# A change to a kernel

A Trainium2 kernel in raw Bass for eight cores. Each change is traced through the code before it is run; then its result is given, and at the end why.

## The inputs

From the reference program:

~~~python
D_MODEL = 1024
BATCH = 8
SEQ = 2048
DEPTH = 2
DEC_BATCH = 128
DEC_SEQ = 4
PAST_LEN = 16384
PAGE_SIZE = 128
EXPAND = 2
D_MIX = EXPAND * D_MODEL
D_A = D_MIX // 2
D_B = D_MIX - D_A
N_HEADS_A = 8
HEAD_DIM_A = D_A // N_HEADS_A
N_HEADS_B = 8
CONV_A_W = 31
CONV_B_W = 3
D_IN = 3 * D_A + 4 * D_B
RMS_EPS = 1e-6
LN_EPS = 1e-5
kernel_name = "hybrid_conformer_shortconv_decode_step"
def setup_inputs(seed: int = 0) -> dict:
    key = jax.random.key(seed)
    ks = jax.random.split(key, 14)
    f32 = jnp.float32
    x_prompt = jax.random.normal(ks[0], (BATCH, SEQ, D_MODEL), f32)
    x_sample = jax.random.normal(ks[1], (DEC_BATCH, DEC_SEQ, D_MODEL), f32)
    state_conv_a = 0.5 * jax.random.normal(ks[2], (DEPTH, DEC_BATCH, CONV_A_W - 1, D_A), f32)
    state_conv_b = 0.5 * jax.random.normal(ks[3], (DEPTH, DEC_BATCH, CONV_B_W - 1, D_B), f32)
    norm_g = 1.0 + 0.02 * jax.random.normal(ks[4], (DEPTH, D_MODEL), f32)
    w_in = jax.random.normal(ks[5], (DEPTH, D_MODEL, D_IN), f32) * D_MODEL ** -0.5
    conv_a_w = jax.random.normal(ks[6], (DEPTH, CONV_A_W, D_A), f32) * CONV_A_W ** -0.5
    conv_a_b = 0.01 * jax.random.normal(ks[7], (DEPTH, D_A), f32)
    ln_a_g = 1.0 + 0.02 * jax.random.normal(ks[8], (DEPTH, D_A), f32)
    ln_a_b = 0.01 * jax.random.normal(ks[9], (DEPTH, D_A), f32)
    conv_b_w = jax.random.normal(ks[10], (DEPTH, CONV_B_W, D_B), f32) * CONV_B_W ** -0.5
    w_out = jax.random.normal(ks[11], (DEPTH, D_MIX, D_MODEL), f32) * D_MIX ** -0.5
    final_g = 1.0 + 0.02 * jax.random.normal(ks[12], (D_MODEL,), f32)
    return {"x_prompt": x_prompt, "x_sample": x_sample,
            "state_conv_a": state_conv_a, "state_conv_b": state_conv_b,
            "norm_g": norm_g, "w_in": w_in, "conv_a_w": conv_a_w, "conv_a_b": conv_a_b,
            "ln_a_g": ln_a_g, "ln_a_b": ln_a_b, "conv_b_w": conv_b_w, "w_out": w_out,
            "final_g": final_g}
~~~

## The kernel

This version passes the check below. Parts that the changes do not touch are left out, as marked.

~~~python
from contextlib import ExitStack
import numpy as np
import concourse.bass as bass
import concourse.mybir as mybir
from concourse.bass_utils import run_bass_kernel_spmd
F32 = mybir.dt.float32
BF16 = mybir.dt.bfloat16
AF = mybir.ActivationFunctionType
ALU = mybir.AluOpType
N_CORES = 8
D = 1024
DEPTH = 2
SEQ = 2048
NS = 16
DS = 4
NSD = NS * DS
T = SEQ + NSD
KC = 8
WA = 31
WB = 3
RMS_EPS = 1e-6
LN_EPS = 1e-5
BLOCKS = [(0, 424), (424, 424), (848, 424), (1272, 424), (1696, 416)]
NB = len(BLOCKS)
BW = 424
NPL = SEQ - BLOCKS[-1][0]
# ... lines 27 to 39 stand in the diff
class Res:
    __slots__ = ("name", "w", "r")
    def __init__(self, name):
        self.name = name
        self.w = None
        self.r = []
class Op:
    __slots__ = ("eng", "fn", "deps", "idx", "sig", "cnt", "chan", "name")
class Prog:
    ENGS = ("pe", "act", "dve", "pool", "sp")
    def __init__(self):
        self.ops = {e: [] for e in self.ENGS}
        self.chan_ops = {}
    def op(self, eng, fn, reads=(), writes=(), chan=None, name="", relaxed=()):
        if not RELAX_INPLACE:
            relaxed = ()
        o = Op()
        o.eng, o.fn, o.chan, o.name = eng, fn, chan, name
        o.sig = False
        o.cnt = 0
        o.idx = len(self.ops[eng])
        deps = set()
        for r in reads:
            if r.w is not None and not (r in relaxed and r.w.eng == eng and r.w.chan is None):
                deps.add(r.w)
        for w in writes:
            rel = w in relaxed
            if w.w is not None and not (rel and w.w.eng == eng and w.w.chan is None):
                deps.add(w.w)
            for x in w.r:
                if not (rel and x.eng == eng and x.chan is None):
                    deps.add(x)
        deps.discard(o)
        keep = []
        for d in deps:
            if d.chan is None and chan is None and d.eng == eng:
                if eng == "pe":
                    continue
                if o.idx - d.idx > K_SAME:
                    continue
            keep.append(d)
            d.sig = True
        o.deps = keep
        for r in reads:
            r.r.append(o)
        for w in writes:
            w.w = o
            w.r = []
        self.ops[eng].append(o)
        if chan is not None:
            self.chan_ops.setdefault(chan, []).append(o)
        return o
    def emit(self, nc, block, sems, chan_sems, final_waits):
# ... lines 93 to 104 left out
        def run(eng_name):
            def body(e):
                waited = {}
                for o in self.ops[eng_name]:
                    need = {}
                    for d in o.deps:
                        s = chan_sems[d.chan] if d.chan is not None else sems[d.eng]
# ... lines 112 to 117 left out
                    ins = o.fn(e)
                    if o.chan is not None:
                        ins.then_inc(chan_sems[o.chan], 16)
                    elif o.sig:
                        ins.then_inc(sems[eng_name], 1)
                if eng_name == "sp":
                    for ch in final_waits:
                        e.wait_ge(chan_sems[ch], chan_total[ch])
            return body
        block.tensor(run("pe"))
        block.scalar(run("act"))
        block.vector(run("dve"))
        block.gpsimd(run("pool"))
        block.sync(run("sp"))
def build_nc():
    nc = bass.Bass("TRN2", target_bir_lowering=False)
    P = Prog()
    es = ExitStack()
    def din(name, shape, dt=F32):
        return nc.dram_tensor(name, list(shape), dt, kind="ExternalInput").ap()
    def dout(name, shape, dt=F32):
        return nc.dram_tensor(name, list(shape), dt, kind="ExternalOutput").ap()
    xT = din("xT", [128, KC, T])
    w_in_r = din("w_in_r", [DEPTH, 56, 128, 1024])
    w_out_r = din("w_out_r", [DEPTH, 16, 128, 1024])
# ... lines 143 to 149 stand in the diff
    y_fm = dout("y_fm", [128, KC, T])
    oa_p = dout("oa_p", [128, DEPTH, 8, WA - 1])
    ob_p = dout("ob_p", [128, DEPTH, 8, WB - 1])
    oa_copy = dout("oa_copy", [DEPTH, NS, WA - 1 - DS, D])
    oa_new = dout("oa_new", [128, DEPTH, 8, NSD])
    ob_new = dout("ob_new", [128, DEPTH, 8, NSD])
    def sb(name, shape, dt):
        return es.enter_context(nc.sbuf_tensor(name, list(shape), dt))
# ... lines 158 to 182 stand in the diff
    ones_v = sb("ones_v", [128, 128], BF16)
    ones_n = sb("ones_n", [128, 128], BF16)
    vecs = sb("vecs_sb", [128, 72], F32)
    cbias = sb("cbias", [128, 16], F32)
    cw_a = sb("cw_a_sb", [128, DEPTH, 8, 4 * NG], F32)
    cw_b = sb("cw_b_sb", [128, DEPTH, 8, WB], F32)
    psum = es.enter_context(nc.psum_tensor("ps", [128, 8, 512], F32))
    R = Res
    x_r = [[R(f"x{k}_{b}") for b in range(NB)] for k in range(KC)]
    h_r = [[R(f"h{k}_{b}") for b in range(NB)] for k in range(KC)]
    y_r = [[R(f"y{k}_{b}") for b in range(NB)] for k in range(4)]
# ... lines 194 to 203 stand in the diff
    d2_r = [R("d20"), R("d21")]
    cb_r = [R("cb0"), R("cb1")]
    th_r = [R(f"th{i}") for i in range(NTH)]
    sz_r = [R(f"sz{i}") for i in range(NSZ)]
    rstd_r = [R("rstd0"), R("rstd1")]
    tt_r = [R("tt0"), R("tt1")]
    acc_r = [R("acc0"), R("acc1")]
    oa_r = [R(f"oa{j}") for j in range(8)]
    ob_r = [R(f"ob{j}") for j in range(8)]
    hista_r, histb_r = R("hista"), R("histb")
    vecs_r, cmat_r, cwa_r, cwb_r = R("vecs"), R("cmat"), R("cwa"), R("cwb")
    ones_r = R("ones")
    cbias_r = R("cbias")
    bank_r = [R(f"bank{i}") for i in range(8)]
    class Rot:
        def __init__(self, ids):
            self.ids = list(ids)
            self.i = 0
        def next(self):
# ... lines 223 to 235 stand in the diff
        return name
    ch_c = [chan(f"const{i}") for i in range(5)]
    ch_x = [[chan(f"x{b}_{q}") for q in range(4)] for b in range(NB)]
# ... lines 239 to 245 stand in the diff
    ch_copy = chan("copy")
    def bank(i, n):
        return psum[:, i, 0:n]
    for b, (c0, n) in enumerate(BLOCKS):
        for q in range(4):
            P.op("sp", (lambda e, c0=c0, n=n, q=q: e.dma_start(out=x_sb[:, 2 * q:2 * q + 2, c0:c0 + n], in_=xT[:, 2 * q:2 * q + 2, c0:c0 + n])),
                 writes=[x_r[2 * q][b], x_r[2 * q + 1][b]], chan=ch_x[b][q])
    P.op("act", lambda e: e.dma_start(out=vecs[:], in_=vecs_d), writes=[vecs_r], chan=ch_c[0])
# ... lines 254 to 266 stand in the diff
            for j in range(4 * half, 4 * half + 4):
                for c in (8 + j, j, 16 + j):
                    wseq.append(w_in_r[l, c])
            for kk in range(4):
                wseq.append(w_out_r[l, 4 * half + kk])
        for half in range(2):
            for j in range(4 * half, 4 * half + 4):
                for c in (48 + j, 24 + j, 32 + j, 40 + j):
                    wseq.append(w_in_r[l, c])
            for kk in range(4):
                wseq.append(w_out_r[l, 8 + 4 * half + kk])
    wstate = {"loaded": 0, "next": 0}
    def w_prefetch(upto):
        while wstate["loaded"] < min(upto, len(wseq)):
# ... lines 281 to 287 stand in the diff
        wstate["next"] += k
        w_prefetch(start + NW)
        return [(start + i) % NW for i in range(k)]
    def mm_group(bk, n, pairs, reads):
        def fn(e):
            ins = None
            for i, (l_, r_) in enumerate(pairs):
# ... lines 295 to 307 stand in the diff
                out=sq[:, s, :, 0:n], in_=x_sb[:, 2 * kp:2 * kp + 2, c0:c0 + n], func=AF.Square)),
                reads=[x_r[2 * kp][b], x_r[2 * kp + 1][b]], writes=[sq_r[s]])
            def fn(e, s=s, kp=kp):
                ins = None
                for i in range(2):
                    ins = e.matmul(bank(bk, n), lhsT=ones_s[:], rhs=sq[:, s, i, 0:n],
# ... lines 314 to 333 stand in the diff
                    tile_ap, tres = th_t[:, oi, 0:n], th_r[oi]
                else:
# ... lines 336 to 348 stand in the diff
                pairs = [(wsl[:, slots[kk], m * 128:(m + 1) * 128], y_sb[:, kk, c0:c0 + n]) for kk in range(4)]
                mm_group(bk, n, pairs, reads=[w_r[s] for s in slots] + [y_r[kk][b] for kk in range(4)])
# ... lines 351 to 384 stand in the diff
                for q in range(4):
# ... lines 386 to 428 stand in the diff
        cbc = cbias[:, s["l"] * 8 + s["j"]:s["l"] * 8 + s["j"] + 1]
        P.op("dve", (lambda e: e.scalar_tensor_tensor(out=tt_t[:, it, 0:n], in0=bank(bd, n), scalar=cbc, in1=rstd_t[:, t, 0:n],
                                                      op0=ALU.add, op1=ALU.mult)),
             reads=[bank_r[bd], rstd_r[t], cbias_r], writes=[tt_r[it]])
    def st_silu(s):
        n, it, o = BLOCKS[s["b"]][1], s["tt"], s["l"] * 8 + s["j"]
        gcol, bcol = vecs[:, 32 + o:33 + o], vecs[:, 48 + o:49 + o]
        P.op("act", (lambda e: e.activation(out=tt_t[:, it, 0:n], in_=tt_t[:, it, 0:n], func=AF.Silu, scale=gcol, bias=bcol)),
             reads=[tt_r[it], vecs_r], writes=[tt_r[it]])
    def st_y(s):
        b, it, isz = s["b"], s["tt"], s["sz"]
        c0, n = BLOCKS[b]
# ... lines 441 to 490 stand in the diff
                op0=ALU.add, op1=ALU.mult)),
                reads=[bank_r[bv], th_r[ith]], writes=[oa_r[j]])
        rp = rot_rep.next()
        rn = npr + 4 * (NG - 1)
        for q in range(4):
            def fn(e, q=q):
                u = ubuf[32 * q:32 * q + 32, c0:c0 + rn]
                src = bass.AP(u.tensor, u.offset, [list(u.ap[0]), [1, 4], [1, rn]])
# ... lines 499 to 520 stand in the diff
        P.op("sp", (lambda e: e.dma_start(out=oa_new[:, l], in_=oa_t[:, :, WA - 1:])), reads=oa_r, chan=ch_oa)
    def b_hist(l, j):
        P.op("dve", (lambda e: e.tensor_copy(vbuf[:, VS:VS + (WB - 1) * NS], histb[:, l, j, :])),
             reads=[histb_r], writes=[vh_r])
    def b_step(l, j, b, slots):
        c0, n = BLOCKS[b]
        jj = j % 4
        last = b == NB - 1
        npr = NPL if last else n
        s_zb, s_gb, s_gc, s_hb = slots
        bzb = pool_all.next()
        proj(s_zb, b, bzb)
        if b == 0:
            b_hist(l, j)
        isz = rot_sz.next()
        P.op("act", (lambda e: e.activation(out=sz_t[:, isz, 0:n], in_=bank(bzb, n), func=AF.Silu)),
             reads=[bank_r[bzb]], writes=[sz_r[isz]])
        bgb = pool_all.next()
        proj(s_gb, b, bgb)
        P.op("dve", (lambda e: e.tensor_tensor(out=sz_t[:, isz, 0:n], in0=bank(bgb, n), in1=sz_t[:, isz, 0:n], op=ALU.mult)),
             reads=[bank_r[bgb], sz_r[isz]], writes=[sz_r[isz]])
        bgc = pool_all.next()
        proj(s_gc, b, bgc)
        igc = rot_th.next()
        P.op("act", (lambda e: e.activation(out=th_t[:, igc, 0:n], in_=bank(bgc, n), func=AF.Copy)),
             reads=[bank_r[bgc]], writes=[th_r[igc]])
        bhb = pool_all.next()
        proj(s_hb, b, bhb)
        P.op("dve", (lambda e: e.tensor_tensor(out=vbuf[:, VH + c0:VH + c0 + npr], in0=bank(bhb, npr), in1=th_t[:, igc, 0:npr], op=ALU.mult)),
             reads=[bank_r[bhb], th_r[igc]], writes=[v_r[b]])
        if last:
            P.op("dve", (lambda e: e.tensor_tensor(out=vbuf[:, VS + (WB - 1) * NS:VW], in0=psum[:, bhb, npr:n], in1=th_t[:, igc, npr:n], op=ALU.mult)),
                 reads=[bank_r[bhb], th_r[igc]], writes=[vs_r])
            P.op("dve", (lambda e: e.tensor_tensor(out=ob_t[:, j, :], in0=psum[:, bhb, npr - (WB - 1):n], in1=th_t[:, igc, npr - (WB - 1):n], op=ALU.mult)),
                 reads=[bank_r[bhb], th_r[igc]], writes=[ob_r[j]])
        parts = [(0, npr, lambda k: vbuf[:, c0 + k:c0 + k + npr], [v_r[b], (v_r[b - 1] if b else vpad_r)])]
        if last:
            parts.append((npr, n, lambda k: vbuf[:, VS + NS * k:VS + NS * k + NSD], [vs_r, vh_r]))
        iac = rot_acc.next()
        for a0, a1, vsl, creads in parts:
            for k in range(WB):
                wcol = cw_b[:, l, j, k:k + 1]
                if k == 0:
                    P.op("dve", (lambda e, a0=a0, a1=a1, vsl=vsl, wcol=wcol: e.tensor_scalar_mul(out=acc[:, iac, a0:a1], in0=vsl(0), scalar1=wcol)),
                         reads=creads + [cwb_r], writes=[acc_r[iac]])
                else:
                    P.op("dve", (lambda e, a0=a0, a1=a1, vsl=vsl, wcol=wcol, k=k: e.scalar_tensor_tensor(
                        out=acc[:, iac, a0:a1], in0=vsl(k), scalar=wcol, in1=acc[:, iac, a0:a1], op0=ALU.mult, op1=ALU.add)),
                        reads=creads + [cwb_r, acc_r[iac]], writes=[acc_r[iac]])
        P.op("dve", (lambda e: e.tensor_tensor(out=y_sb[:, jj, c0:c0 + n], in0=acc[:, iac, 0:n], in1=sz_t[:, isz, 0:n], op=ALU.mult)),
             reads=[acc_r[iac], sz_r[isz]], writes=[y_r[jj][b]])
    def b_finish(l):
# ... lines 573 to 625 stand in the diff
        sem_ctx[e] = es.enter_context(nc.semaphore(f"s_{e}"))
    chan_sems = {c: es.enter_context(nc.semaphore(f"c_{c}")) for c in chans}
    block = es.enter_context(nc.Block())
    P.emit(nc, block, sem_ctx, chan_sems, final_waits)
    es.close()
    return nc
_NC_CACHE = {}
def _get_nc():
    if "nc" not in _NC_CACHE:
        _NC_CACHE["nc"] = build_nc()
    return _NC_CACHE["nc"]
def _prep_shared(norm_g, w_in, conv_a_w, conv_a_b, ln_a_g, ln_a_b, conv_b_w, w_out, final_g):
    f = np.float32
    w_in_r = np.ascontiguousarray(
        np.asarray(w_in, f).reshape(DEPTH, KC, 128, 56, 128).transpose(0, 3, 2, 1, 4)).reshape(DEPTH, 56, 128, 1024)
    w_out_r = np.ascontiguousarray(np.asarray(w_out, f).reshape(DEPTH, 16, 128, 1024))
    wpad = np.concatenate([np.zeros((DEPTH, 1, D), f), np.asarray(conv_a_w, f)], axis=1)
    cw_a = np.ascontiguousarray(
        wpad.reshape(DEPTH, NG, 4, 8, 4, 32).transpose(5, 2, 0, 3, 1, 4)).reshape(128, DEPTH, 8, 4 * NG)
    cw_b = np.ascontiguousarray(np.asarray(conv_b_w, f).reshape(DEPTH, WB, 8, 128).transpose(3, 0, 2, 1))
    def pv(v):
        return np.asarray(v, f).reshape(-1, 8, 128).transpose(2, 0, 1).reshape(128, -1)
    vecs = np.ascontiguousarray(np.concatenate(
        [pv(norm_g), pv(conv_a_b), pv(ln_a_g), pv(ln_a_b), pv(np.asarray(final_g, f)[None])], axis=1))
    cmat = np.zeros((128, 160), f)
    cmat[:, 0:128] = np.eye(128, dtype=f) - f(1.0 / 128)
    cmat[:, 128:160] = 0.5 * np.repeat(np.eye(32, dtype=f), 4, axis=0)
    return dict(w_in_r=w_in_r, w_out_r=w_out_r, cw_a=cw_a, cw_b=cw_b, vecs=vecs, cmat=cmat)
def kernel(x_prompt, x_sample, state_conv_a, state_conv_b, norm_g, w_in, conv_a_w, conv_a_b,
           ln_a_g, ln_a_b, conv_b_w, w_out, final_g):
    f = np.float32
    nc = _get_nc()
    shared = _prep_shared(norm_g, w_in, conv_a_w, conv_a_b, ln_a_g, ln_a_b, conv_b_w, w_out, final_g)
    x_prompt = np.asarray(x_prompt, f)
    x_sample = np.asarray(x_sample, f)
    state_conv_a = np.asarray(state_conv_a, f)
    state_conv_b = np.asarray(state_conv_b, f)
    in_maps = []
    for c in range(N_CORES):
        xs = x_sample[NS * c:NS * (c + 1)].transpose(1, 0, 2).reshape(NS * DS, D)
        xt = np.concatenate([x_prompt[c], xs], axis=0)
# ... lines 667 to 673 stand in the diff
        in_maps.append(m)
    res = run_bass_kernel_spmd(nc, in_maps, core_ids=list(range(N_CORES)))
    y_prompt = np.empty((N_CORES, SEQ, D), f)
    y_sample = np.empty((N_CORES * NS, DS, D), f)
    na_p = np.empty((DEPTH, N_CORES, WA - 1, D), f)
    nb_p = np.empty((DEPTH, N_CORES, WB - 1, D), f)
    na_s = np.empty((DEPTH, N_CORES * NS, WA - 1, D), f)
    nb_s = np.empty((DEPTH, N_CORES * NS, WB - 1, D), f)
    for c in range(N_CORES):
        r = res.results[c]
        yfm = np.asarray(r["y_fm"], f)
        ytm = yfm.transpose(2, 1, 0).reshape(T, D)
        y_prompt[c] = ytm[:SEQ]
        y_sample[NS * c:NS * (c + 1)] = ytm[SEQ:].reshape(DS, NS, D).transpose(1, 0, 2)
        oap = np.asarray(r["oa_p"], f)
        na_p[:, c] = oap.transpose(1, 3, 2, 0).reshape(DEPTH, WA - 1, D)
        obp = np.asarray(r["ob_p"], f)
        nb_p[:, c] = obp.transpose(1, 3, 2, 0).reshape(DEPTH, WB - 1, D)
        na_s[:, NS * c:NS * (c + 1), :WA - 1 - DS] = np.asarray(r["oa_copy"], f)
        oan = np.asarray(r["oa_new"], f).reshape(128, DEPTH, 8, DS, NS)
        na_s[:, NS * c:NS * (c + 1), WA - 1 - DS:] = oan.transpose(1, 4, 3, 2, 0).reshape(DEPTH, NS, DS, D)
# ... lines 695 to 697 left out
~~~

## The check

Each version is built for the chip and then run in the instruction-level simulator with its race detector on. The run must end, and the outputs must be finite and agree with the reference within bounds. A version can fail by a data race, a semaphore race, a deadlock, NaN or inf, wrong values, a read of memory that it has not written, or a refusal by the build. The simulator fills memory that was never written with NaN and refuses most reads of bytes that still belong to an earlier tile.

## Change 1, to the kernel above

~~~diff
--- before.py
+++ after.py
@@ -27,13 +27,12 @@
 NW = 9
 UP = 31
 UHN = (WA - 1) * NS
-USW = NS * (WA + DS)
+USW = NS * (WA - 1 + DS)
 NG = 8
 RW = BW + 4 * (NG - 1)
-RSW = NSD * NG
-NR = 3
-VH = 2
-VS = VH + SEQ
+NR = 4
+VH = UP
+VS = UP + SEQ
 VW = VS + NS * (WB - 1 + DS)
 K_SAME = 3
 RELAX_INPLACE = False
@@ -143,7 +142,7 @@
     cw_a_d = din("cw_a", [128, DEPTH, 8, 4 * NG])
     cw_b_d = din("cw_b", [128, DEPTH, 8, WB])
     vecs_d = din("vecs", [128, 72])
-    hist_a_d = din("hist_a", [128, DEPTH, 8, UHN])
+    hist_a_d = din("hist_a", [128, DEPTH, 8, UHN + WA])
     hist_b_d = din("hist_b", [128, DEPTH, 8, (WB - 1) * NS])
     sa_orig = din("sa_orig", [DEPTH, NS, WA - 1, D])
     cmat_d = din("cmat", [128, 160])
@@ -158,25 +157,29 @@
     x_sb = sb("x_sb", [128, KC, T], F32)
     h_sb = sb("h_sb", [128, KC, T], BF16)
     y_sb = sb("y_sb", [128, 4, T], BF16)
-    ubuf = sb("ubuf", [128, UP + SEQ], BF16)
+    ubuf = sb("ubuf", [128, VW], BF16)
+    vbuf = ubuf
     usam = sb("usam", [128, USW], BF16)
     rep = sb("rep", [128, NR, 4, RW], BF16)
-    reps = sb("reps", [128, 4, RSW], BF16)
-    vbuf = sb("vbuf", [128, VW], BF16)
     wsl = sb("wsl", [128, NW, 1024], BF16)
     wc = sb("wc", [128, 2, 4 * NG, 32], BF16)
     sq = sb("sq", [128, 2, 2, BW], BF16)
     d2 = sb("d2", [128, 2, BW], BF16)
     cb = sb("cb", [128, 2, BW], BF16)
-    NTH, NSZ = 2, 5
+    NTH, NSZ, NRR = 2, 6, 2
     th_t = sb("th_t", [128, NTH, BW], F32)
     sz_t = sb("sz_t", [128, NSZ, BW], F32)
     rstd_t = sb("rstd_t", [128, 2, BW], F32)
     tt_t = sb("tt_t", [128, 2, BW], F32)
-    acc = sb("acc", [128, 2, BW], F32)
+    acc_f = sb("acc", [128, 32 * WA], F32)
+    acc = acc_f[:, 0:2 * BW].rearrange("p (a n) -> p a n", a=2)
+    prod = acc_f[:, 0:32 * WA].rearrange("p (n k) -> p n k", k=WA)
+    cbs = sb("cbs", [128, NSD], BF16)
+    rr_t = sb("rr_t", [128, NRR, BW], F32)
+    cmat16 = sb("cmat16", [128, 128], BF16)
     oa_t = sb("oa_t", [128, 8, WA - 1 + NSD], F32)
     ob_t = sb("ob_t", [128, 8, WB - 1 + NSD], F32)
-    hista = sb("hista", [128, UHN], F32)
+    hista = sb("hista", [128, UHN + WA], F32)
     histb = sb("histb", [128, DEPTH, 8, (WB - 1) * NS], F32)
     cmat = sb("cmat_sb", [128, 160], F32)
     ones_s = sb("ones_s", [128, 128], BF16)
@@ -194,10 +197,11 @@
     u_r = [R(f"u{b}") for b in range(NB)]
     us_r, uh_r = R("usam"), R("uhist")
     rep_r = [R(f"rep{i}") for i in range(NR)]
-    reps_r = R("reps")
-    v_r = [R(f"v{b}") for b in range(NB)]
+    v_r = u_r
+    cbs_r, cm16_r = R("cbs"), R("cm16")
+    rr_r = [R(f"rr{i}") for i in range(NRR)]
     vs_r, vh_r = R("vsam"), R("vhist")
-    pad_r, vpad_r = R("pad"), R("vpad")
+    pad_r = vpad_r = R("pad")
     w_r = [R(f"w{i}") for i in range(NW)]
     wc_r = [R("wc0"), R("wc1")]
     sq_r = [R("sq0"), R("sq1")]
@@ -223,13 +227,11 @@
             v = self.ids[self.i % len(self.ids)]
             self.i += 1
             return v
-    pool_a = Rot([0, 1, 2])
-    pool_c = Rot([5, 6, 7])
+    pool_o = Rot(range(4))
     pool_all = Rot(range(8))
-    VARB = 3
     rot_th, rot_sz, rot_sq = Rot(range(NTH)), Rot(range(NSZ)), Rot(range(2))
     rot_d2, rot_cb, rot_acc, rot_rep = Rot(range(2)), Rot(range(2)), Rot(range(2)), Rot(range(NR))
-    rot_rs, rot_tt = Rot(range(2)), Rot(range(2))
+    rot_rr, rot_tt = Rot(range(NRR)), Rot(range(2))
     chans = []
     def chan(name):
         chans.append(name)
@@ -239,7 +241,6 @@
     ch_w = [chan(f"w{i}") for i in range(NW)]
     ch_hista = chan("hista")
     ch_rep = [chan(f"rep{i}") for i in range(NR)]
-    ch_reps = chan("reps")
     ch_out = [chan(f"out{i}") for i in range(NTH + NSZ)]
     ch_oa = chan("oa")
     ch_ob = chan("ob")
@@ -254,13 +255,10 @@
     P.op("act", lambda e: e.dma_start(out=cmat[:], in_=cmat_d), writes=[cmat_r], chan=ch_c[1])
     P.op("act", lambda e: e.dma_start(out=cw_a[:], in_=cw_a_d), writes=[cwa_r], chan=ch_c[2])
     P.op("act", lambda e: e.dma_start(out=cw_b[:], in_=cw_b_d), writes=[cwb_r], chan=ch_c[3])
-    P.op("act", lambda e: e.dma_start(out=histb[:], in_=hist_b_d), writes=[histb_r], chan=ch_c[4])
     P.op("dve", lambda e: e.memset(ones_s[:], 1.0 / D), writes=[ones_r])
     P.op("dve", lambda e: e.memset(ones_v[:], 1.0 / 128), writes=[ones_r])
     P.op("dve", lambda e: e.memset(ones_n[:], -1.0 / 128), writes=[ones_r])
     P.op("dve", lambda e: e.memset(ubuf[:, 0:UP], 0.0), writes=[pad_r])
-    P.op("dve", lambda e: e.memset(usam[:, 0:NS], 0.0), writes=[pad_r])
-    P.op("dve", lambda e: e.memset(vbuf[:, 0:VH], 0.0), writes=[vpad_r])
     wseq = []
     for l in range(DEPTH):
         for half in range(2):
@@ -281,7 +279,7 @@
             i = wstate["loaded"]
             s = i % NW
             P.op("pool", (lambda e, i=i, s=s: e.dma_start(out=wsl[:, s, :], in_=wseq[i])),
-                 writes=[w_r[s]], chan=ch_w[s], name=f"wload{i}")
+                 reads=([x_r[7][3 if i < 6 else 4]] if 3 <= i < NW else []), writes=[w_r[s]], chan=ch_w[s], name=f"wload{i}")
             wstate["loaded"] += 1
     def w_get_batch(k):
         start = wstate["next"]
@@ -295,13 +293,18 @@
                 ins = e.matmul(bank(bk, n), lhsT=l_, rhs=r_, start=(i == 0), stop=(i == len(pairs) - 1))
             return ins
         P.op("pe", fn, reads=reads, writes=[bank_r[bk]])
-    def proj(slot, b, bk):
+    def proj(slot, b, bk, by_k=False):
         c0, n = BLOCKS[b]
+        if by_k:
+            for k in range(KC):
+                P.op("pe", (lambda e, k=k: e.matmul(bank(bk, n), lhsT=wsl[:, slot, k * 128:(k + 1) * 128], rhs=h_sb[:, k, c0:c0 + n],
+                                                    start=(k == 0), stop=(k == KC - 1))),
+                     reads=[w_r[slot], h_r[k][b]], writes=[bank_r[bk]])
+            return
         mm_group(bk, n, [(wsl[:, slot, k * 128:(k + 1) * 128], h_sb[:, k, c0:c0 + n]) for k in range(KC)],
                  reads=[w_r[slot]] + [h_r[k][b] for k in range(KC)])
-    def rms_stats(b, pl):
+    def rms_stats(b, bk):
         c0, n = BLOCKS[b]
-        bk = pl.next()
         for kp in range(4):
             s = rot_sq.next()
             P.op("act", (lambda e, s=s, kp=kp: e.activation(
@@ -314,20 +317,20 @@
                                    start=(kp == 0 and i == 0), stop=(kp == 3 and i == 1))
                 return ins
             P.op("pe", fn, reads=[sq_r[s], ones_r], writes=[bank_r[bk]])
-        rs = rot_rs.next()
-        P.op("act", (lambda e: e.activation(out=rstd_t[:, rs, 0:n], in_=bank(bk, n), func=AF.Ln, bias=RMS_EPS)),
-             reads=[bank_r[bk]], writes=[rstd_r[rs]])
-        P.op("act", (lambda e: e.activation(out=rstd_t[:, rs, 0:n], in_=rstd_t[:, rs, 0:n], func=AF.Exp, scale=-0.5)),
-             reads=[rstd_r[rs]], writes=[rstd_r[rs]])
+        rs = rot_rr.next()
+        P.op("act", (lambda e: e.activation(out=rr_t[:, rs, 0:n], in_=bank(bk, n), func=AF.Ln, bias=RMS_EPS)),
+             reads=[bank_r[bk]], writes=[rr_r[rs]])
+        P.op("act", (lambda e: e.activation(out=rr_t[:, rs, 0:n], in_=rr_t[:, rs, 0:n], func=AF.Exp, scale=-0.5)),
+             reads=[rr_r[rs]], writes=[rr_r[rs]])
         return rs
-    def rms_apply(gcol0, b, rs, final=False):
+    def rms_apply(gcol0, b, rs, final=False, ks=range(KC)):
         c0, n = BLOCKS[b]
-        for k in range(KC):
+        for k in ks:
             if not final:
                 P.op("dve", (lambda e, k=k: e.scalar_tensor_tensor(
                     out=h_sb[:, k, c0:c0 + n], in0=x_sb[:, k, c0:c0 + n], scalar=vecs[:, gcol0 + k:gcol0 + k + 1],
-                    in1=rstd_t[:, rs, 0:n], op0=ALU.mult, op1=ALU.mult)),
-                    reads=[x_r[k][b], rstd_r[rs], vecs_r], writes=[h_r[k][b]])
+                    in1=rr_t[:, rs, 0:n], op0=ALU.mult, op1=ALU.mult)),
+                    reads=[x_r[k][b], rr_r[rs], vecs_r], writes=[h_r[k][b]])
             else:
                 oi = (b * KC + k) % (NTH + NSZ)
                 if oi < NTH:
@@ -336,13 +339,12 @@
                     tile_ap, tres = sz_t[:, oi - NTH, 0:n], sz_r[oi - NTH]
                 P.op("dve", (lambda e, k=k, tile_ap=tile_ap: e.scalar_tensor_tensor(
                     out=tile_ap, in0=x_sb[:, k, c0:c0 + n], scalar=vecs[:, gcol0 + k:gcol0 + k + 1],
-                    in1=rstd_t[:, rs, 0:n], op0=ALU.mult, op1=ALU.mult)),
-                    reads=[x_r[k][b], rstd_r[rs], vecs_r], writes=[tres])
+                    in1=rr_t[:, rs, 0:n], op0=ALU.mult, op1=ALU.mult)),
+                    reads=[x_r[k][b], rr_r[rs], vecs_r], writes=[tres])
                 P.op("sp", (lambda e, k=k, tile_ap=tile_ap: e.dma_start(out=y_fm[:, k, c0:c0 + n], in_=tile_ap)),
                      reads=[tres], chan=ch_out[oi])
-    def out_round(pl, hook=None, after=None):
+    def out_round(pl, hook=None):
         slots = w_get_batch(4)
-        rs_of = {}
         for b, (c0, n) in enumerate(BLOCKS):
             for m in range(KC):
                 bk = pl.next()
@@ -351,34 +353,35 @@
                 P.op("dve", (lambda e, bk=bk, m=m, c0=c0, n=n: e.tensor_tensor(
                     out=x_sb[:, m, c0:c0 + n], in0=x_sb[:, m, c0:c0 + n], in1=bank(bk, n), op=ALU.add)),
                     reads=[bank_r[bk], x_r[m][b]], writes=[x_r[m][b]])
-                if hook is not None and m % 2 == 1:
-                    hook()
-                if after is not None and m == 3 and b >= 2:
-                    after[1](b - 2, rs_of[b - 2])
-            if after is not None and b >= 1:
-                rs_of[b - 1] = after[0](b - 1)
-        if after is not None:
-            after[1](NB - 2, rs_of[NB - 2])
-            rs_of[NB - 1] = after[0](NB - 1)
-            after[1](NB - 1, rs_of[NB - 1])
+                if hook is not None:
+                    hook(b, m)
     def a_head_prep(l, j):
         s = j % 2
         P.op("dve", (lambda e: e.tensor_tensor(
             out=wc[:, s, :, :], in0=cmat[:, 128:160].unsqueeze(1).broadcast_to([128, 4 * NG, 32]),
             in1=cw_a[:, l, j, :].unsqueeze(2).broadcast_to([128, 4 * NG, 32]), op=ALU.mult)),
             reads=[cmat_r, cwa_r], writes=[wc_r[s]])
+    def a_hist_load(l, j):
+        P.op("sp", (lambda e: e.dma_start(out=hista[:], in_=hist_a_d[:, l, j])), writes=[hista_r], chan=ch_hista)
     def a_hist(l, j):
-        P.op("sp", (lambda e: e.dma_start(out=hista[:], in_=hist_a_d[:, l, j])), writes=[hista_r], chan=ch_hista)
-        P.op("dve", (lambda e: e.tensor_scalar_mul(out=usam[:, NS:NS + UHN], in0=hista[:], scalar1=2.0)),
+        P.op("dve", (lambda e: e.tensor_scalar_mul(out=usam[:, 0:UHN], in0=hista[:, 0:UHN], scalar1=2.0)),
              reads=[hista_r], writes=[uh_r])
-    q_conv, q_mean, q_var, q_tt, q_silu, q_y = [], [], [], [], [], []
+    def a_samp(hf):
+        t0 = 32 * hf
+        def win(e):
+            u = usam[:, t0:t0 + 32]
+            return bass.AP(u.tensor, u.offset, [list(u.ap[0]), [1, 32], [NS, WA]])
+        P.op("dve", (lambda e: e.scalar_tensor_tensor(
+            out=prod[:, :, :], in0=win(e), scalar=0.5, in1=hista[:, UHN:UHN + WA].unsqueeze(1).broadcast_to([128, 32, WA]),
+            op0=ALU.mult, op1=ALU.mult)),
+            reads=[us_r, uh_r, hista_r], writes=acc_r)
+        P.op("dve", (lambda e: e.tensor_reduce(out=cbs[:, t0:t0 + 32], in_=prod[:, :, :], axis=mybir.AxisListType.X, op=ALU.add)),
+             reads=acc_r, writes=[cbs_r])
     def st_conv(s):
         l, j, b = s["l"], s["j"], s["b"]
-        c0, n = BLOCKS[b]
-        last = b == NB - 1
-        npr = NPL if last else n
+        npr = NPL if b == NB - 1 else BLOCKS[b][1]
         ms, rp = j % 2, s["rep"]
-        s["bd"] = bd = pool_c.next()
+        bd = s["bd"]
         def fn(e):
             ins = None
             for m in range(NG):
@@ -386,43 +389,39 @@
                     w = wc[:, ms, 4 * m + q, :]
                     ins = e.matmul(psum[32 * q:32 * q + 32, bd, 0:npr], lhsT=w, rhs=rep[:, rp, q, 4 * m:4 * m + npr],
                                    start=(m == 0), stop=False, tile_position=(0, 32 * q), skip_group_check=True)
-                if last:
-                    for q in range(4):
-                        w = wc[:, ms, 4 * m + q, :]
-                        ins = e.matmul(psum[32 * q:32 * q + 32, bd, npr:n], lhsT=w, rhs=reps[:, q, NSD * m:NSD * m + NSD],
-                                       start=False, stop=False, tile_position=(0, 32 * q), skip_group_check=True)
             return ins
-        P.op("pe", fn, reads=[wc_r[ms], rep_r[rp]] + ([reps_r] if last else []), writes=[bank_r[bd]])
+        P.op("pe", fn, reads=[wc_r[ms], rep_r[rp]], writes=[bank_r[bd]])
         s["cb"] = ic = rot_cb.next()
-        P.op("dve", (lambda e: e.tensor_copy(cb[:, ic, 0:n], bank(bd, n))), reads=[bank_r[bd]], writes=[cb_r[ic]])
+        P.op("dve", (lambda e: e.tensor_copy(cb[:, ic, 0:npr], bank(bd, npr))), reads=[bank_r[bd]], writes=[cb_r[ic]])
     def st_mean(s):
         n, bd, ic = BLOCKS[s["b"]][1], s["bd"], s["cb"]
-        P.op("pe", (lambda e: e.matmul(bank(bd, n), lhsT=ones_n[:], rhs=cb[:, ic, 0:n], start=False, stop=True, skip_group_check=True)),
-             reads=[cb_r[ic], ones_r], writes=[bank_r[bd]])
+        last = s["b"] == NB - 1
+        npr = NPL if last else n
+        def fn(e):
+            ins = e.matmul(bank(bd, npr), lhsT=ones_n[:], rhs=cb[:, ic, 0:npr], start=False, stop=True, skip_group_check=True)
+            if last:
+                ins = e.matmul(psum[:, bd, npr:n], lhsT=cmat16[:], rhs=cbs[:], start=False, stop=True, skip_group_check=True)
+            return ins
+        P.op("pe", fn, reads=[cb_r[ic], ones_r] + ([cbs_r, cm16_r] if last else []), writes=[bank_r[bd]])
         s["d2"] = i2 = rot_d2.next()
         cbc = cbias[:, s["l"] * 8 + s["j"]:s["l"] * 8 + s["j"] + 1]
         P.op("act", (lambda e: e.activation(out=d2[:, i2, 0:n], in_=bank(bd, n), func=AF.Square, bias=cbc)),
              reads=[bank_r[bd], cbias_r], writes=[d2_r[i2]])
-    def st_var(pair):
+    def st_var(pair, vb):
         nn = [BLOCKS[s["b"]][1] for s in pair]
         for t, s in enumerate(pair):
-            n = nn[t]
-            mm_group(VARB + t, n, [(ones_v[:], d2[:, s["d2"], 0:n])], reads=[d2_r[s["d2"]], ones_r])
+            mm_group(vb + t, nn[t], [(ones_v[:], d2[:, s["d2"], 0:nn[t]])], reads=[d2_r[s["d2"]], ones_r])
+            s["rs"] = t
         n = min(nn)
-        if len(pair) == 2 and nn[0] == nn[1]:
-            P.op("act", (lambda e: e.activation(out=rstd_t[:, :, 0:n], in_=psum[:, VARB:VARB + 2, 0:n], func=AF.Ln, bias=LN_EPS)),
-                 reads=[bank_r[VARB], bank_r[VARB + 1]], writes=rstd_r)
-            P.op("act", (lambda e: e.activation(out=rstd_t[:, :, 0:n], in_=rstd_t[:, :, 0:n], func=AF.Exp, scale=-0.5)),
-                 reads=rstd_r, writes=rstd_r)
-        else:
-            for t, s in enumerate(pair):
-                P.op("act", (lambda e, t=t, n=nn[t]: e.activation(out=rstd_t[:, t, 0:n], in_=bank(VARB + t, n), func=AF.Ln, bias=LN_EPS)),
-                     reads=[bank_r[VARB + t]], writes=[rstd_r[t]])
-            for t, s in enumerate(pair):
-                P.op("act", (lambda e, t=t, n=nn[t]: e.activation(out=rstd_t[:, t, 0:n], in_=rstd_t[:, t, 0:n], func=AF.Exp, scale=-0.5)),
-                     reads=[rstd_r[t]], writes=[rstd_r[t]])
-        for t, s in enumerate(pair):
-            s["rs"] = t
+        P.op("act", (lambda e: e.activation(out=rstd_t[:, :, 0:n], in_=psum[:, vb:vb + 2, 0:n], func=AF.Ln, bias=LN_EPS)),
+             reads=[bank_r[vb], bank_r[vb + 1]], writes=rstd_r)
+        for t in range(2):
+            if nn[t] > n:
+                P.op("act", (lambda e, t=t: e.activation(out=rstd_t[:, t, n:nn[t]], in_=psum[:, vb + t, n:nn[t]], func=AF.Ln, bias=LN_EPS)),
+                     reads=[bank_r[vb + t]], writes=[rstd_r[t]])
+        nx = max(nn)
+        P.op("act", (lambda e: e.activation(out=rstd_t[:, :, 0:nx], in_=rstd_t[:, :, 0:nx], func=AF.Exp, scale=-0.5)),
+             reads=rstd_r, writes=rstd_r)
     def st_tt(s):
         n, bd, t = BLOCKS[s["b"]][1], s["bd"], s["rs"]
         s["tt"] = it = rot_tt.next()
@@ -441,50 +440,36 @@
         jj = s["j"] % 4
         P.op("dve", (lambda e: e.tensor_tensor(out=y_sb[:, jj, c0:c0 + n], in0=tt_t[:, it, 0:n], in1=sz_t[:, isz, 0:n], op=ALU.mult)),
              reads=[tt_r[it], sz_r[isz]], writes=[y_r[jj][b]])
-    def hook_g():
-        if len(q_var) >= 2:
-            pair = [q_var.pop(0), q_var.pop(0)]
-            st_var(pair)
-            q_tt.extend(pair)
-    def hook_v():
-        while q_y:
-            st_y(q_y.pop(0))
-        if q_conv:
-            s = q_conv.pop(0)
-            st_conv(s)
-            q_mean.append(s)
-        while q_tt:
-            s = q_tt.pop(0)
-            st_tt(s)
-            q_silu.append(s)
-    def hook_z():
-        if q_mean:
-            s = q_mean.pop(0)
-            st_mean(s)
-            q_var.append(s)
-        while q_silu:
-            s = q_silu.pop(0)
-            st_silu(s)
-            q_y.append(s)
-    def a_step(l, j, b, slots):
+    q_conv, q_var, q_tt, q_silu, q_y, q_samp = [], [], [], [], [], []
+    def a_step(st, by_k, pre_v):
+        l, j, b, g = st["l"], st["j"], st["b"], st["g"]
         c0, n = BLOCKS[b]
-        sg, sv, szw = slots
+        sg, sv, szw = st["slots"]
+        odd = g % 2
         last = b == NB - 1
         npr = NPL if last else n
-        bg = pool_a.next()
-        proj(sg, b, bg)
+        bg, bv, bz = (1, 2, 3) if odd else (0, 1, 0)
+        proj(sg, b, bg, by_k)
         ith = rot_th.next()
         P.op("act", (lambda e: e.activation(out=th_t[:, ith, 0:n], in_=bank(bg, n), func=AF.Tanh, scale=0.5)),
              reads=[bank_r[bg]], writes=[th_r[ith]])
-        hook_g()
-        bv = pool_a.next()
+        if odd:
+            pair = q_conv[0:2] if len(q_conv) >= 2 else []
+            del q_conv[0:len(pair)]
+            for s in pair:
+                st_conv(s)
+        elif q_var:
+            st_var(q_var, 2)
+            q_tt.extend(q_var)
+            q_var.clear()
+        pre_v()
         proj(sv, b, bv)
         P.op("dve", (lambda e: e.scalar_tensor_tensor(
             out=ubuf[:, UP + c0:UP + c0 + npr], in0=th_t[:, ith, 0:npr], scalar=1.0, in1=bank(bv, npr), op0=ALU.add, op1=ALU.mult)),
             reads=[bank_r[bv], th_r[ith]], writes=[u_r[b]])
         if last:
             P.op("dve", (lambda e: e.scalar_tensor_tensor(
-                out=usam[:, NS + UHN:USW], in0=th_t[:, ith, npr:n], scalar=1.0, in1=psum[:, bv, npr:n], op0=ALU.add, op1=ALU.mult)),
+                out=usam[:, UHN:USW], in0=th_t[:, ith, npr:n], scalar=1.0, in1=psum[:, bv, npr:n], op0=ALU.add, op1=ALU.mult)),
                 reads=[bank_r[bv], th_r[ith]], writes=[us_r])
             P.op("dve", (lambda e: e.scalar_tensor_tensor(
                 out=oa_t[:, j, :], in0=th_t[:, ith, npr - (WA - 1):n], scalar=1.0, in1=psum[:, bv, npr - (WA - 1):n],
@@ -499,22 +484,55 @@
                 return e.dma_start(out=rep[:, rp, q, 0:rn], in_=src)
             P.op("sp", fn, reads=[u_r[b], (u_r[b - 1] if b else pad_r)], writes=[rep_r[rp]] if q == 0 else [], chan=ch_rep[rp])
         rep_r[rp].w = P.ops["sp"][-1]
-        if last:
-            for q in range(4):
-                def fns(e, q=q):
-                    u = usam[32 * q:32 * q + 32, 0:RSW]
-                    src = bass.AP(u.tensor, u.offset, [list(u.ap[0]), [NS, 4], [1, RSW]])
-                    return e.dma_start(out=reps[:, q, :], in_=src)
-                P.op("sp", fns, reads=[us_r, uh_r, pad_r], writes=[reps_r] if q == 0 else [], chan=ch_reps)
-            reps_r.w = P.ops["sp"][-1]
-        hook_v()
-        bz = pool_a.next()
+        if odd:
+            for s in pair:
+                st_mean(s)
+                q_var.append(s)
+        while q_tt:
+            s = q_tt.pop(0)
+            st_tt(s)
+            q_silu.append(s)
         proj(szw, b, bz)
         isz = rot_sz.next()
         P.op("act", (lambda e: e.activation(out=sz_t[:, isz, 0:n], in_=bank(bz, n), func=AF.Silu)),
              reads=[bank_r[bz]], writes=[sz_r[isz]])
-        hook_z()
-        q_conv.append({"l": l, "j": j, "b": b, "rep": rp, "sz": isz})
+        while q_silu:
+            s = q_silu.pop(0)
+            st_silu(s)
+            st_y(s)
+        st["rep"], st["sz"], st["bd"] = rp, isz, 4 + g % 4
+        q_conv.append(st)
+        if last:
+            a_samp(0)
+            q_samp.append(1)
+        elif q_samp:
+            a_samp(q_samp.pop())
+    def drain_hook(b, m):
+        at = b * KC + m
+        if at == 0 and q_samp:
+            a_samp(q_samp.pop())
+        if at in (1, 13):
+            st_var(q_var, 2)
+            pool_o.i = 0
+            q_tt.extend(q_var)
+            q_var.clear()
+        elif at == 5:
+            for s in q_conv:
+                st_conv(s)
+        elif at == 9:
+            for s in q_conv:
+                st_mean(s)
+                q_var.append(s)
+            q_conv.clear()
+        elif at in (4, 18):
+            while q_tt:
+                s = q_tt.pop(0)
+                st_tt(s)
+                st_silu(s)
+                q_y.append(s)
+        elif at in (6, 20):
+            while q_y:
+                st_y(q_y.pop(0))
     def a_finish(l):
         P.op("dve", (lambda e: e.tensor_scalar_mul(out=oa_t[:], in0=oa_t[:], scalar1=0.5)), reads=oa_r, writes=oa_r)
         P.op("sp", (lambda e: e.dma_start(out=oa_p[:, l], in_=oa_t[:, :, 0:WA - 1])), reads=oa_r, chan=ch_oa)
@@ -573,53 +591,71 @@
         P.op("sp", (lambda e: e.dma_start(out=ob_p[:, l], in_=ob_t[:, :, 0:WB - 1])), reads=ob_r, chan=ch_ob)
         P.op("sp", (lambda e: e.dma_start(out=ob_new[:, l], in_=ob_t[:, :, WB - 1:])), reads=ob_r, chan=ch_ob)
     w_prefetch(NW)
+    P.op("dve", (lambda e: e.tensor_copy(cmat16[:], cmat[:, 0:128])), reads=[cmat_r], writes=[cm16_r])
     P.op("pe", (lambda e: e.matmul(psum[:, 7, 0:16], lhsT=cmat[:, 0:128], rhs=vecs[:, 16:32], start=True, stop=True)),
          reads=[cmat_r, vecs_r], writes=[bank_r[7]])
     P.op("act", (lambda e: e.activation(out=cbias[:], in_=psum[:, 7, 0:16], func=AF.Copy)),
          reads=[bank_r[7]], writes=[cbias_r])
     a_head_prep(0, 0)
-    rot_drain = [hook_v, hook_z, hook_g]
+    rs_of = {}
     for l in range(DEPTH):
         if l == 0:
-            for b in range(NB):
-                rs = rms_stats(b, pool_a)
-                rms_apply(0, b, rs)
+            rs_of[0] = rms_stats(0, 4)
+            rms_apply(0, 0, rs_of[0])
+            rs_of[1] = rms_stats(1, 5)
         for half in range(2):
             for j in range(4 * half, 4 * half + 4):
                 slots = w_get_batch(3)
-                a_hist(l, j)
                 for b in range(NB):
-                    a_step(l, j, b, slots)
-                    if b == 1 and j + 1 < 8:
-                        a_head_prep(l, j + 1)
-            st = {"i": 0}
-            def drain():
-                if st["i"] > 0:
-                    rot_drain[(st["i"] - 1) % 3]()
-                st["i"] += 1
-            out_round(pool_a, hook=drain)
-            for _ in range(2):
-                for f in rot_drain:
-                    f()
+                    st = {"l": l, "j": j, "b": b, "g": (j % 4) * NB + b, "slots": slots}
+                    def pre_v():
+                        if j == 0 and b + 1 < NB:
+                            rms_apply(l * 8, b + 1, rs_of[b + 1])
+                            if b + 2 < NB and b + 2 not in rs_of:
+                                rs_of[b + 2] = rms_stats(b + 2, 6 + b % 2)
+                    a_step(st, j == 0, pre_v)
+                    if b == 1:
+                        a_hist_load(l, j)
+                    if b == 3:
+                        a_hist(l, j)
+                        if j + 1 < 8:
+                            a_head_prep(l, j + 1)
+            pool_o.i = 0
+            out_round(pool_o, hook=drain_hook)
         a_finish(l)
+        rs_of.clear()
+        if l == 0:
+            P.op("act", lambda e: e.dma_start(out=histb[:], in_=hist_b_d), writes=[histb_r], chan=ch_c[4])
         for half in range(2):
             for j in range(4 * half, 4 * half + 4):
                 slots = w_get_batch(4)
                 for b in range(NB):
                     b_step(l, j, b, slots)
-            nxt = None
-            if half == 1:
-                if l + 1 < DEPTH:
-                    a_head_prep(l + 1, 0)
-                    nxt = ((lambda b: rms_stats(b, pool_all)), (lambda b, rs, l=l: rms_apply((l + 1) * 8, b, rs)))
-                else:
-                    nxt = ((lambda b: rms_stats(b, pool_all)), (lambda b, rs: rms_apply(64, b, rs, final=True)))
-            out_round(pool_all, after=nxt)
-        for l2 in [l]:
-            b_finish(l2)
+            hook = None
+            if half == 1 and l + 1 < DEPTH:
+                a_head_prep(l + 1, 0)
+                def hook(b, m):
+                    if b == 1 and m == 3:
+                        rs_of[0] = rms_stats(0, pool_all.next())
+                    elif b == 2 and m == 3:
+                        rs_of[1] = rms_stats(1, pool_all.next())
+                    elif b == 3:
+                        rms_apply((l + 1) * 8, 0, rs_of[0], ks=[m])
+                    elif b == 4 and m == 3:
+                        rs_of[2] = rms_stats(2, pool_all.next())
+            elif half == 1:
+                def hook(b, m):
+                    if m == 1 and b >= 1:
+                        rs_of[b - 1] = rms_stats(b - 1, pool_all.next())
+                    elif m == 5 and b >= 1:
+                        rms_apply(64, b - 1, rs_of[b - 1], final=True)
+            out_round(pool_all, hook=hook)
+        b_finish(l)
         if l == 0:
             for l2 in range(DEPTH):
                 P.op("act", (lambda e, l2=l2: e.dma_start(out=oa_copy[l2], in_=sa_orig[l2, :, DS:WA - 1, :])), chan=ch_copy)
+    rs_of[NB - 1] = rms_stats(NB - 1, pool_all.next())
+    rms_apply(64, NB - 1, rs_of[NB - 1], final=True)
     final_waits = ch_out + [ch_oa, ch_ob, ch_copy]
     sem_ctx = {}
     for e in Prog.ENGS:
@@ -667,7 +703,9 @@
         xT = np.ascontiguousarray(xt.reshape(T, KC, 128).transpose(2, 1, 0))
         sa = state_conv_a[:, NS * c:NS * (c + 1)]
         sbb = state_conv_b[:, NS * c:NS * (c + 1)]
-        hist_a = np.ascontiguousarray(sa.reshape(DEPTH, NS, WA - 1, 8, 128).transpose(4, 0, 3, 2, 1)).reshape(128, DEPTH, 8, (WA - 1) * NS)
+        hist_a = np.concatenate([
+            sa.reshape(DEPTH, NS, WA - 1, 8, 128).transpose(4, 0, 3, 2, 1).reshape(128, DEPTH, 8, (WA - 1) * NS),
+            np.asarray(conv_a_w, f).reshape(DEPTH, WA, 8, 128).transpose(3, 0, 2, 1)], axis=3)
         hist_b = np.ascontiguousarray(sbb.reshape(DEPTH, NS, WB - 1, 8, 128).transpose(4, 0, 3, 2, 1)).reshape(128, DEPTH, 8, (WB - 1) * NS)
         m = dict(shared)
         m.update(xT=xT, hist_a=hist_a, hist_b=hist_b, sa_orig=np.ascontiguousarray(sa))
~~~

### Trace

**Step 1. Hunks in order.**
- Constants: `USW` 560→544, `RSW` gone, `NR` 3→4, `VH = UP` (2→31), `VS = UP + SEQ` (2079), so `VW` = 2175.
- `hist_a` and `hista` widen by `WA` columns of conv weights.
- SBUF: `vbuf = ubuf`, `reps` gone, `NSZ` 6, `acc_f` with the views `acc` and `prod`, new `cbs`, `rr_t`, `cmat16`.
- Resources: `v_r = u_r`, `pad_r = vpad_r`, new `cbs_r`, `cm16_r`, `rr_r`.
- Rotators: `pool_o` on banks 0-3; `pool_a`, `pool_c`, `VARB` removed.
- The `histb` load moves after `a_finish` of layer 0; two pad memsets leave; early weight loads gain a read of `x_r[7]`.
- `proj` gets `by_k`; rms uses `rr_t`; `out_round` takes `hook(b, m)`.
- `a_samp` computes the sample convolution on DVE; `st_conv`, `st_mean`, `st_var` and `a_step` are rescheduled, with `drain_hook` for the tail.
- The driver loops, the final rms and the host `hist_a` change.

**Step 2. SBUF space.** In bytes per partition: x 67584, h 33792, y 16896, ubuf 4350, usam 1088, rep 14464, wsl 18432, wc 4096, sq 3392, d2 and cb 3392, th 3392, sz 10176, rstd 3392, tt 3392, acc 3968, cbs 128, rr 3392, cmat16 256, oa 3008, ob 2112, hista 2044, histb 2048, cmat 640, ones 768, vecs 288, cbias 64, cw_a 2048, cw_b 192. The total is 208794. The Trainium skill's SBUF page gives about 208 KiB usable, so about 4,000 bytes remain for padding.

**Step 3. The alias of `vbuf` on `ubuf`, ordering.** Does a v write overtake a rep DMA still reading u? The v write has `writes=[v_r[b]]`, which is `u_r[b]`, and the rep DMA lists `u_r[b]` and `u_r[b - 1]` as reads, so the write waits on its channel. The pad columns 0..30 are zeroed once and v writes start at 31. Sample columns 2079..2174 belong to `vs_r` and `vh_r`, and u never reaches them: 31+2048 = 2079. Ordering holds.

**Step 4. The alias, indices.** The v write is `vbuf[:, VH + c0:VH + c0 + npr]`, so token t now stands at column 31+t. The convolution in `b_step` is outside every hunk and reads `vbuf[:, c0 + k:c0 + k + npr]`. Is that still the right window? Tap k for token t needs token t-2+k.
- With the old `VH` = 2 that is column t+k, which is what the line reads.
- With `VH` = 31 it is column 29+t+k.
- Block 0, token 0, k=2: the line reads column 2, a zero of the pad, and should read 31. Token 28, k=2 reads column 30, again zero.
- Block 1, c0=424, k=2, first token: column 426 holds token 395, where token 424 is wanted.
- Block 4, c0=1696: column 1698 holds token 1667, where 1696 is wanted.

Every prompt output of the short convolution is 29 tokens late. Nothing else moves that view: the slice is on `vbuf` itself, and `vbuf` is `ubuf` from column 0. The sample part reads `VS + NS * k`, consistent with its writes. All bytes read are written, and they lie in blocks b-1, b or the pad, so neither NaN nor a race follows. The values are finite and wrong.

**Step 5. Does the sample convolution hold?** `win` covers t0..t0+31 plus 16k, at most column 32+31+480 = 543 of 544. Token d*16+s at tap k is time d+k, correct with 30 history rows. `hista[:, UHN:UHN + WA]` carries weights in (l, j, k) order from the host. `prod` needs 992 floats, all of `acc_f`; both `acc_r` are written. `cbs` for g=4 is filled at the ends of g=4 and g=5 and read by the mean at g=7; the overwrite comes at g=9. The `hista` reload is emitted at g=6 after those reads. The reduction writes bf16 `cbs` from fp32 `prod`; the Trainium skill does not say that a builder objects, so a small refusal risk stays.

**Step 6. PSUM groups.** Conv with `start=(m == 0)` writes columns 0..npr of each quadrant. The PSUM page says such a matmul clears the bits of the whole bank in the quadrants it touches, so the later `cmat16` matmul with `start=False` on columns 352..415 overwrites, as wanted. Does any other group open in that bank between conv and mean? Conv runs in banks 4-7 at odd g; `rms_stats` in `pre_v` at g=1 uses bank 7 but the pair is empty there, and at g=3 none is issued. The bank resources order engines.

**Step 7. Pipeline tail.** Pairs (0,1) convolve at g=3, (16,17) at g=19; 18 and 19 remain. In `drain_hook`, 16 and 17 reach `y_sb` at 6, before block 1's matmuls at 8; 18 and 19 reach it at 20, before block 3's at 24. Pair (14,15), which carries block 0, finishes in g=18. `rep` slots: g+4 reuses the slot of g, whose conv is emitted by g+3 at the latest. `sz` slots: the y of g=2 comes at g=6, its reuse at g=8.

**Step 8. rms slots and moved loads.** `rr_t` has two slots: block 2 takes slot 0 after block 0's apply, in layer 0 and at `b == 4` of the layer change. `histb` is loaded before the first `b_hist`, with `histb_r` as the edge. The weight-load reads of `x_r[7]` refer to loads on SP that wait on nothing, so no cycle forms.

**Step 9. Forecast.** Build, ordering and the branch A pipeline appear sound. The certain fault is in `b_step`: the prompt window kept the offset for a pad of 2 while `VH` became 31. It strikes every core and both layers, feeds `w_out` and spreads through the residual into `y_prompt`, far beyond rounding. A refusal over the bf16 reduction is the only earlier candidate, and is less likely. The run is expected to end with finite outputs that differ from the reference.

Verdict before the run: it gives wrong values (chance of passing: 3 in 100).

### Result

The version was refused by the build.

~~~text
ValueError: Not accumulating in float32! This might be a precision bug. Fix or silence `with nc.allow_low_precision(reason=...):`
  line 665, in build_nc: P.emit(nc, block, sem_ctx, chan_sems, final_waits)
  line 128, in emit: block.vector(run("dve"))
  line 117, in body: ins = o.fn(e)
  line 378, in <lambda>: P.op("dve", (lambda e: e.tensor_reduce(out=cbs[:, t0:t0 + 32], in_=prod[:, :, :], axis=mybir.AxisListType.X, op=ALU.add)),
~~~

## Trying a fix

The message says that a reduction does not accumulate in float32. Its line 378 is the `tensor_reduce` in `a_samp`: `prod` is a float32 view of `acc_f`, but `out` is `cbs`, declared BF16, so 31 products per token would be summed into a bfloat16 result. Change 1 added that line; step 5 named it only as a small risk. A repair has to sum into a float32 tile and round afterwards, because `st_mean` multiplies `cbs` by the bfloat16 `cmat16`. A separate tile keeps that matmul unchanged. The fault of step 4, hidden behind the refusal, is mended too: the prompt window in `b_step` has to start at `VH - (WB - 1)`, that is column 29.

~~~diff
--- before.py
+++ after.py
@@ -176,4 +176,5 @@
     prod = acc_f[:, 0:32 * WA].rearrange("p (n k) -> p n k", k=WA)
     cbs = sb("cbs", [128, NSD], BF16)
+    cbf = sb("cbf", [128, NSD], F32)
     rr_t = sb("rr_t", [128, NRR, BW], F32)
     cmat16 = sb("cmat16", [128, 128], BF16)
@@ -200,4 +201,5 @@
     v_r = u_r
     cbs_r, cm16_r = R("cbs"), R("cm16")
+    cbf_r = R("cbf")
     rr_r = [R(f"rr{i}") for i in range(NRR)]
     vs_r, vh_r = R("vsam"), R("vhist")
@@ -376,6 +378,8 @@
             op0=ALU.mult, op1=ALU.mult)),
             reads=[us_r, uh_r, hista_r], writes=acc_r)
-        P.op("dve", (lambda e: e.tensor_reduce(out=cbs[:, t0:t0 + 32], in_=prod[:, :, :], axis=mybir.AxisListType.X, op=ALU.add)),
-             reads=acc_r, writes=[cbs_r])
+        P.op("dve", (lambda e: e.tensor_reduce(out=cbf[:, t0:t0 + 32], in_=prod[:, :, :], axis=mybir.AxisListType.X, op=ALU.add)),
+             reads=acc_r, writes=[cbf_r])
+        P.op("dve", (lambda e: e.tensor_copy(cbs[:, t0:t0 + 32], cbf[:, t0:t0 + 32])),
+             reads=[cbf_r], writes=[cbs_r])
     def st_conv(s):
         l, j, b = s["l"], s["j"], s["b"]
@@ -572,5 +576,5 @@
             P.op("dve", (lambda e: e.tensor_tensor(out=ob_t[:, j, :], in0=psum[:, bhb, npr - (WB - 1):n], in1=th_t[:, igc, npr - (WB - 1):n], op=ALU.mult)),
                  reads=[bank_r[bhb], th_r[igc]], writes=[ob_r[j]])
-        parts = [(0, npr, lambda k: vbuf[:, c0 + k:c0 + k + npr], [v_r[b], (v_r[b - 1] if b else vpad_r)])]
+        parts = [(0, npr, lambda k: vbuf[:, VH - (WB - 1) + c0 + k:VH - (WB - 1) + c0 + k + npr], [v_r[b], (v_r[b - 1] if b else vpad_r)])]
         if last:
             parts.append((npr, n, lambda k: vbuf[:, VS + NS * k:VS + NS * k + NSD], [vs_r, vh_r]))
~~~

The reduction now ends in float32 and a copy rounds it, with `cbf_r` and `cbs_r` ordering reduction, copy and matmul. The new tile takes 256 bytes, so the total of step 2 becomes 209050 of about 208 KiB. The window reads columns 29 to 2078, within the pad and the listed blocks. What remains is a further fault in the Vector, Pool or SP streams, which the refusal left unbuilt, or in the rescheduled pipeline. A pass is likelier than not. Chance of passing: 80 in 100.

The patched version passed the check.

The run confirms that the build accepts the float32 sum and that the patched version, not run on a chip, passes. It does not prove the window hunk, which no run tested alone. The try said that a repair has to sum into a float32 tile; that was too strict, because the message also offers `nc.allow_low_precision`. No run shows whether the refused line would have given other values. The patch cures both faults and keeps the alias and the sample convolution on DVE. It gives up 256 bytes per partition and one more Vector copy in each `a_samp` call.

## Why change 1 failed

The message gives the rule: the reduction has to accumulate in float32 unless `nc.allow_low_precision` permits less. The two builds show that the output's dtype decided it here: from the same float32 `prod`, the builder refused a bf16 output and accepted a float32 one. Before the change no `tensor_reduce` handled the sample tokens: they were convolved on the tensor engine, through `reps` into PSUM.

The window's rule is that a reader moves with its writer: `VH - (WB - 1)` was 0 while `VH` was 2, so the bare `c0 + k` was right only there.

The trace in hindsight. Step 5 reached the deciding line, noting "The reduction writes bf16 `cbs` from fp32 `prod`", but left only "a small refusal risk". Step 9 then wrote that the build appeared sound, called the refusal "less likely" and ranked a value fault first, although the check counts a refusal by the build as a failure and a refusal comes before any run. The BF16 declaration of `cbs` and `op=ALU.add` into it were both printed.

The fault found in step 4, a second one, holds by the code. Its effect on the outputs was not run: the build stopped the failing version first, and the patched version mends both places together. The byte total of 208794 in step 2 recounts correctly. Step 8 is wrong on one slot number: layer 0 calls `rms_stats` five times, so at the layer change block 0 takes slot 1 of `rr_t`, and block 2 reuses slot 1, not slot 0; its conclusion that the reuse follows block 0's apply stands.

To carry over. When a change adds a `tensor_reduce` with add, check the dtype of its output tile: this builder refuses a bf16 destination without `allow_low_precision`, even from float32 input, and does so before any wrong value can appear.
